# A change to a kernel

A Trainium2 kernel in raw Bass. Each change is traced through the code before it is run; then its result is given, and at the end why.

## The inputs

From the reference program:

~~~python
D_MODEL = 1024
BATCH = 1
SEQ = 512
DEPTH = 2
DEC_BATCH = 8
DEC_SEQ = 1
PAST_LEN = 2048
PAGE_SIZE = 128
MIX_WIDTH = D_MODEL
HEAD_DIM = 64
NSA_WIDTH = MIX_WIDTH // 2
NSA_HEADS = NSA_WIDTH // HEAD_DIM
NSA_KV_HEADS = 2
HEADS_PER_KV = NSA_HEADS // NSA_KV_HEADS
KV_WIDTH = NSA_KV_HEADS * HEAD_DIM
N_BRANCH = 3
CMP_STRIDE = 16
CMP_BLOCK = 2 * CMP_STRIDE
CMP_HIDDEN = HEAD_DIM
SEL_BLOCK = 64
SEL_TOPN = 16
WINDOW = 512
ROPE_THETA = 500000.0
ROPE_DIM = HEAD_DIM // 4
Q_BLOCK = 64
RWKV_WIDTH = MIX_WIDTH - NSA_WIDTH
RWKV_HEAD = 64
RWKV_HEADS = RWKV_WIDTH // RWKV_HEAD
DECAY_LORA = 64
AAA_LORA = 64
GATE_LORA = 128
NSA_PROJ = NSA_WIDTH + 6 * KV_WIDTH + N_BRANCH * NSA_HEADS
RWKV_PROJ = 3 * RWKV_WIDTH + DECAY_LORA + AAA_LORA + GATE_LORA
IN_PROJ = NSA_PROJ + RWKV_PROJ
D_FF = 2816
CONV_WIDTH = 3
NORM_EPS = 1e-6
LNX_EPS = 64e-5
NEG = -1e30
FORCED_SCORE = 1e9
kernel_name = "hybrid_nsa_rwkv7_convffn_step"
~~~

The reference program's inputs, by name, type and shape:

~~~text
x_prompt: float32 [1, 512, 1024]
x_sample: float32 [8, 1, 1024]
cache_kv: float32 [2, 160, 128, 4, 2, 64]
page_table: int32 [8, 16]
state_win: float32 [2, 8, 512, 2, 2, 64]
state_wkv: float32 [2, 8, 8, 64, 64]
state_shift: float32 [2, 8, 1792]
state_conv: float32 [2, 8, 2, 2816]
norm_mix_pre: float32 [2, 1024]
norm_mix_post: float32 [2, 1024]
norm_ffn_pre: float32 [2, 1024]
norm_ffn_post: float32 [2, 1024]
w_in: float32 [2, 1024, 3096]
w_out: float32 [2, 1024, 1024]
cmp_pe: float32 [2, 2, 32, 64]
cmp_w1: float32 [2, 2, 32, 64, 64]
cmp_w2: float32 [2, 2, 64, 64]
rwkv_mu: float32 [2, 1792]
rwkv_w0: float32 [2, 512]
rwkv_w_up: float32 [2, 64, 512]
rwkv_a0: float32 [2, 512]
rwkv_a_up: float32 [2, 64, 512]
rwkv_g_up: float32 [2, 128, 512]
rwkv_k_k: float32 [2, 512]
rwkv_k_a: float32 [2, 512]
rwkv_r_k: float32 [2, 8, 64]
rwkv_lnx_w: float32 [2, 512]
rwkv_lnx_b: float32 [2, 512]
ffn_w_up: float32 [2, 1024, 5632]
ffn_conv_w: float32 [2, 3, 2816]
ffn_conv_b: float32 [2, 2816]
ffn_w_down: float32 [2, 2816, 1024]
~~~

## The kernel

This version passes the check below. Parts that the changes do not touch are left out, as marked.

~~~python
from contextlib import ExitStack
import math
import numpy as np
import concourse.bass as bass
from concourse import mybir
F32 = mybir.dt.float32
F32R = mybir.dt.float32r
I32 = mybir.dt.int32
ALU = mybir.AluOpType
ACT = mybir.ActivationFunctionType
AX = mybir.AxisListType.X
P = 128
D_MODEL, SEQ, DEPTH, DEC, PAST, PAGE = 1024, 512, 2, 8, 2048, 128
HD, HEADS, GROUPS = 64, 8, 2
PER = HEADS // GROUPS
TOK = SEQ + DEC
HALF = TOK // 2
TQ = TOK // 4
KB = D_MODEL // P
PAGES = PAST // PAGE
N_POOL = (DEC * PAGES) + (DEC * PAGES) // 4
STRIDE, BLOCK = 16, 32
NCP = SEQ // STRIDE - 1
NCS = (PAST + 1) // STRIDE - 1
SELB = 64
NSEL = -(-(PAST + 1) // SELB)
WIN = 512
ROPE, THETA = HD // 4, 500000.0
RW = 512
RJ = RW // P
RP = 3 * RJ + 2
FF = 2816
FT = FF // P
NT = 10
CH = 64
# ... lines 36 to 40 left out
QD = DEC // 2
USLOT = 3
ACT_PAGES = 4
EPS, LNX_EPS = 1e-6, 64e-5
C_IN, N_IN = 0, NT + 1 + RP
C_OUT = N_IN
C_UP = C_OUT + KB
C_DOWN = C_UP + 2 * FT
# ... lines 49 to 55 stand in the diff
                  ("w0", RJ), ("a0", RJ), ("k_k", RJ), ("k_a", RJ), ("r_k", RJ), ("lnw", RJ),
                  ("lnb", RJ), ("cw0", FT), ("cw1", FT), ("cw2", FT), ("cb", FT)]:
# ... lines 58 to 61 left out
CONST = {}
# ... lines 63 to 72 left out
        lo, hi = CONST[name]
# ... lines 74 to 81 left out
    half = ROPE // 2
# ... lines 83 to 215 left out
        first, last = FIRST[t], FIRST[t + 1] - 1
        w, both = w * len(UNITS[first][2]), len(UNITS[first][2]) - 1
# ... lines 218 to 247 left out
        for name, engine, us in (("cmp_part", "ACT", 0.72), ("cmp_sum", "DVE", 2.3), ("cmp_tanh", "ACT", 0.53),
                                 ("cmp_h", "DVE", 0.57), ("cmp_out", "PE", 0.7), ("cmp_keep", "DVE", 0.63)):
            put(name, b, engine, us)
    for name, engine, us in (("c_scores", "PE", 1.6), ("c_max", "DVE", 0.44), ("c_exp", "ACT", 0.6), ("c_weigh", "DVE", 1.0),
                             ("c_same", "PE", 0.8), ("c_impt", "DVE", 0.8), ("c_imp", "PE", 2.6), ("c_top", "DVE", 3.9)):
# ... lines 253 to 263 left out
        for name, engine, us in (("_max", "DVE", 0.57 if kind == "win" else 1.63), ("_max_t", "PE", 0.3), ("_max_r", "DVE", 0.7), ("_max_b", "PE", 0.2),
                                 ("_nm", "DVE", 0.3), ("_exp", "ACT", 0.95 if kind == "win" else 2.0), ("_den", "PE", 0.3), ("_rr", "DVE", 1.6)):
# ... lines 266 to 288 left out
    for key, _, _, after in smp:
# ... lines 290 to 297 left out
    for key, _, _, after in smp:
# ... lines 299 to 312 left out
    smp = sample_thread()
    rows = (step_thread(), *rwkv_threads(), early_thread(), page_thread(smp), att_thread(), smp, load_thread(smp))
# ... lines 315 to 329 left out
U_WK, U_WV = 2 * DEC, 2 * DEC + 2
U_SK, U_SV = U_WV + 2, U_WV + 2 + DEC
# ... lines 332 to 338 left out
    def go(self, ins):
        self.n += 1
        ins.then_inc(self.sem, 1)
    def settle(self):
        self.eng.wait_ge(self.sem, self.n)
    def do(self, ins):
        self.go(ins)
        self.settle()
    def tell(self, sem):
        self.settle()
        self.eng.sem_inc(sem, 1)
def build(nc, I, O):
    with ExitStack() as ctx:
        def sb(name, shape, dt=F32):
            return ctx.enter_context(nc.sbuf_tensor(name, shape, dt))
        def at_bytes(name, base, floats, shape):
            return nc.alloc_sbuf_tensor_at(name, shape, F32R, offset=base + 4 * floats)
        x = sb("x", [P, KB, TOK])
        hm = sb("hm", [P, KB, TOK])
        nsa = sb("nsa", [P, NT, TOK])
# ... lines 359 to 368 stand in the diff
        state = sb("state", [P, RJ, CH])
        rstd = sb("rstd", [P, 2, HALF])
        rows = rstd[:, 1, 0:TQ]
# ... lines 372 to 383 stand in the diff
                a = a.rearrange(f"p ({' '.join(names)}) -> p {' '.join(names)}",
# ... lines 385 to 401 left out
        sq = at(KB, TOK, reset=0)
        pr = at(RP, 1 + TOK, reset=0)
# ... lines 404 to 452 left out
        sums = at(2 * GROUPS)
# ... lines 454 to 481 left out
        smp = nc.alloc_sbuf_tensor_at("smp", [P, RING * KB * P], F32, offset=ring_base)
        w1s = smp[:, 0:2048].rearrange("p (c k e) -> p c k e", c=2, k=STRIDE // 2)
        w2s = smp[:, 2048:2304].rearrange("p (c e) -> p c e", c=2)
# ... lines 485 to 492 stand in the diff
        hf = at(FT, TOK, reset=0)
        gx = at(2, 2 + TOK)
# ... lines 495 to 498 left out
        sq2 = at(KB, TOK)
        sq3 = at(KB, TOK, reset=14272 + FT * TOK)
        HS, HS_IN = 20480, 8432
        in_hi = at_bytes("in_hi", arena_base, HS_IN, [P, KB, TOK])
        in_lo = at_bytes("in_lo", arena_base, HS_IN + KB * TOK, [P, KB, TOK])
        hm_hi = at_bytes("hm_hi", arena_base, HS, [P, KB, TOK])
        hm_lo = at_bytes("hm_lo", arena_base, HS + KB * TOK, [P, KB, TOK])
        hf_lo = at_bytes("hf_lo", arena_base, 0, [P, FT, TOK])
        hf_hi = at_bytes("hf_hi", arena_base, 14272, [P, FT, TOK])
# ... lines 508 to 514 stand in the diff
                 "rope_mm rope_ok nsa_ready gate_sg w1_ready vt_mm vt_ev cmpp_mm cmpp_p cmpp_x cmpp_t cmpp_h kcp_ok at_mm pc_sub pc_exp "
                 "pc_ok pcp_ok sc_mm mx ex sc_v pt_mm pt_ev pv o_ev qpad_ok ss_mm ss_v ss_a "
                 "cmp_h cmp_act cmp_o cmp_k trig_ok phase_ok cmp_b cmp_sum staged_a staged_v w1s_ready u_used kw_new smp_done").split()
        S = {n: ctx.enter_context(nc.semaphore(n)) for n in names}
        T = {n: ctx.enter_context(nc.semaphore("rwkv_" + n)) for n in PER_SC}
        c_ready = [ctx.enter_context(nc.semaphore(f"c_ready{i}")) for i in range(USLOT)]
        SL = [{**S, **counted, **layered[l]} for l in range(DEPTH)]
        x_ok = [ctx.enter_context(nc.semaphore(f"x_ok{k}")) for k in range(KB)]
# ... lines 523 to 525 left out
        ones_ok = ctx.enter_context(nc.semaphore("ones_ok"))
        p_const = ctx.enter_context(nc.semaphore("p_const"))
        y_stored = ctx.enter_context(nc.semaphore("y_stored"))
        block = ctx.enter_context(nc.Block())
        def K(name, rows=P):
# ... lines 531 to 533 left out
            def C(name, i=None):
                lo, hi = COLS[name]
                return par[:, l, lo:hi] if i is None else par[:, l, lo + i:lo + i + 1]
# ... lines 537 to 541 left out
        def bank2(b):
            return ps[:, b:b + 2, 0:HALF]
        def halves(a):
            return a.rearrange("p (h n) -> p h n", h=2)
        def b4(i, n=SC):
# ... lines 547 to 555 stand in the diff
# ... lines 556 to 566 left out
        def load_unit(eng, kind, l, u, lo=0, hi=PAGES):
# ... lines 568 to 580 left out
            dst = slot.rearrange("p (n t) -> p n t", n=PAGES // 2 if u < U_WK else PAGES)[:, lo:]
# ... lines 582 to 584 left out
            for i, r in enumerate(regs):
                eng.dma_start(dst[:, i, :], src[l * N_POOL + r]).then_inc(done, 16)
        @block.sync
        def _(sp):
# ... lines 589 to 606 stand in the diff
                        sp.dma_start(cst[:], I["consts"]).then_inc(const_ok, 16)
                    if n == RING:
                        sp.dma_start(w1p, I["w1_pairs"][l].rearrange("p (c k e) -> p c k e", c=2, k=STRIDE // 2)).then_inc(S["w1_ready"], 16)
                        sp.dma_start(w2p, I["w2_pairs"][l].rearrange("p (c e) -> p c e", c=2)).then_inc(S["w1_ready"], 16)
                        sp.dma_start(pe_p, I["pe_pairs"][l].rearrange("p (c k h) -> p c k h", c=2, k=STRIDE // 2)).then_inc(S["w1_ready"], 16)
                        sp.dma_start(trig, I["trig"].rearrange("p (a t) -> p a t", a=2)).then_inc(S["trig_ok"], 16)
# ... lines 613 to 666 left out
        def _(pe):
            mmul = nc.tensor.matmul
            pe.wait_ge(ones_ok, 1)
            for l in range(DEPTH):
                S = SL[l]
# ... lines 672 to 725 stand in the diff
                        norm_n[0] += 1
                def norm(src):
# ... lines 728 to 734 stand in the diff
                def beside(r):
# ... lines 736 to 766 left out
                    elif r == 11:
# ... lines 768 to 776 stand in the diff
                pe.wait_ge(S["evac_v"], N_IN)
                pe.wait_ge(S["kcp_ok"], 1)
                def decay_products(n, b, ready, done):
                    pe.wait_ge(*ready)
# ... lines 781 to 960 left out
                def att(n, step):
# ... lines 962 to 993 left out
                    elif step == "values":
# ... lines 995 to 997 left out
                        cols = slice(i * P, (i + 1) * P)
                        for a, br in enumerate(brs):
# ... lines 1000 to 1002 left out
                            for k in range(t + 1):
                                at_k = slice((a * (t + 1) + k) * P, (a * (t + 1) + k + 1) * P)
# ... lines 1005 to 1010 stand in the diff
# ... lines 1011 to 1108 left out
                for side, n, step in PAIRED:
# ... lines 1110 to 1115 left out
                    else:
# ... lines 1117 to 1182 stand in the diff
                        o.go(A(gates[:, 0:NQ, :], ps[:, 6, 0:NQ * 24].rearrange("p (t n) -> p t n", n=24), ACT.Copy, scale=0.5, bias=0.5))
                        o.go(A(gates[0:DEC, NQ, :], ps[0:DEC, 6, NQ * 24:(NQ + 1) * 24], ACT.Copy, scale=0.5, bias=0.5))
                        o.tell(S["gate_ev"])
                    elif r == 1:
                        act.wait_ge(S["evac_v"], NT)
# ... lines 1188 to 1203 left out
                    elif r == 11:
                        act.wait_ge(S["cmpp_mm"], 2)
                        o.go(A(kcp, ps[:, 7, 0:NCP], ACT.Copy, scale=0.5))
# ... lines 1207 to 1216 stand in the diff
                        o.tell(S["gate_sg"])
                    act.sem_inc(S["evac_a"], 1)
# ... lines 1219 to 1221 left out
                act.wait_ge(S["evac_v"], N_IN)
                act.wait_ge(pages_ok, 1)
                def one_step(stage):
# ... lines 1225 to 1250 left out
                    elif stage == "store":
                        act.wait_ge(S["rs_out"], 1)
# ... lines 1253 to 1258 stand in the diff
                        act.wait_ge(*at_sc("x1", 1))
# ... lines 1260 to 1384 left out
                for k in range(KB):
                    if k == KB - 2:
                        split_w(C_OUT + 1)
# ... lines 1388 to 1434 stand in the diff
                S = SL[l]
                for i in range(FT):
                    pool.wait_ge(S["evac_v"], N_IN + KB + 2 * i + 1)
# ... lines 1438 to 1444 left out
        def _(dve):
            v = nc.vector
# ... lines 1447 to 1502 stand in the diff
                        scale = HD ** -0.5 if tile < 4 else 1.0
                        if r == 1:
                            dve.wait_ge(S["evac_v"], NT)
# ... lines 1506 to 1531 left out
                    elif r == 10:
                        dve.wait_ge(S["cmpp_t"], 1)
# ... lines 1534 to 1547 stand in the diff
                            dve.wait_ge(const_ok, 16)
# ... lines 1549 to 1643 left out
# ... lines 1644 to 1649 stand in the diff
# ... lines 1650 to 1946 left out
                split_w(C_OUT + 1)
# ... lines 1948 to 1970 stand in the diff
# ... lines 1971 to 1974 left out
                    o.go(v.scalar_tensor_tensor(p_, gx[:, s, 1:1 + SEQ], C("cw1", i), p_, MUL, ADD))
# ... lines 1976 to 1985 stand in the diff
                        dve.wait_ge(S["ffn_t"], FT * l + i - 1)
# ... lines 1987 to 1995 stand in the diff
                    o.do(v.tensor_tensor(halves(hf[:, i, :]), halves(cv[:, i % 2, :]), bank2(2 * (n % 3)), MUL))
# ... lines 1997 to 2009 stand in the diff
# ... lines 2010 to 2058 left out
    cols = {"mix_pre": norm_mix_pre, "mix_post": norm_mix_post, "ffn_pre": norm_ffn_pre, "ffn_post": norm_ffn_post,
            "mu": rwkv_mu, "w0": rwkv_w0, "a0": rwkv_a0, "k_k": rwkv_k_k, "k_a": rwkv_k_a,
            "r_k": arr(rwkv_r_k).reshape(DEPTH, RW), "lnw": rwkv_lnx_w, "lnb": rwkv_lnx_b,
            "cw0": conv_w[:, 0], "cw1": conv_w[:, 1], "cw2": conv_w[:, 2], "cb": ffn_conv_b}
# ... lines 2063 to 2067 left out
        "cols": np.concatenate([tiles(arr(cols[n])) for n in COLS], 2),
# ... lines 2069 to 2084 left out
    arrays, I, O = {}, {}, {}
# ... lines 2086 to 2088 left out
        I[name] = nc.dram_tensor("in_" + name, a.shape, mybir.dt.from_np(a.dtype), kind="ExternalInput").ap()
# ... lines 2090 to 2105 left out
~~~

## The check

Each version is built for the chip and then run in the instruction-level simulator with its race detector on. The run must end, and the outputs must be finite and agree with the reference within bounds. A version can fail by a data race, a semaphore race, a deadlock, NaN or inf, wrong values, a read of memory that it has not written, or a refusal by the build. The simulator fills memory that was never written with NaN and refuses most reads of bytes that still belong to an earlier tile.

## Change 1, to the kernel above

~~~diff
--- before.py
+++ after.py
@@ -49,7 +49,8 @@
 DCH = [(0, 8), (8, 16), (16, FT)]
 N_CHUNK = C_DOWN + 3 * KB
 RING = 3
-RING_HI = 2
+FRONT = 3
+KEEP = 5
 COLS = {}
 _n = 0
 for _name, _w in [("mix_pre", KB), ("mix_post", KB), ("ffn_pre", KB), ("ffn_post", KB), ("mu", RP),
@@ -359,10 +360,11 @@
         ring_base = nc.sbuf_base
         ring = sb("ring", [P, RING, KB * P])
         ring_lo = at_bytes("ring_lo", ring_base, 0, [P, RING, KB * P])
-        ring_hi = sb("ring_hi", [P, RING_HI, KB * P], F32R)
+        ring_hi = sb("ring_hi", [P, 2, KB * P], F32R)
         cst = sb("cst", [P, NCONST])
         par = sb("par", [P, DEPTH, NCOL])
         quarter = sb("quarter", [P, 4])
+        tiny = sb("tiny", [P, 2])
         cb = sb("cb", [P, 2])
         gates = sb("gates", [P, NQ + 1, 24])
         gate_s = sb("gate_s", [ROWS, 3])
@@ -372,12 +374,18 @@
         pages = sb("pages", [1, DEC * PAGES], I32)
         ones = sb("ones", [P, P])
         onesblk = sb("onesblk", [P, P])
-        ARENA = 30900
-        EXTRA = 3788
+        ARENA = 30880
+        EXTRA = 3792
         arena_base = nc.sbuf_base
         arena = sb("arena", [P, ARENA])
         extra = sb("extra", [P, EXTRA])
         where = [0]
+        extra_hi = at_bytes("extra_hi", arena_base + 4 * ARENA, 2048, [P, KB * P])
+        def w_high(l, n):
+            i = (N_CHUNK * l + n) % RING
+            return ring_hi[:, i, :] if i < 2 else extra_hi[:]
+        def w_low(l, n):
+            return ring_lo[:, (N_CHUNK * l + n) % RING, :]
         def shaped(a, shape):
             if len(shape) > 1:
                 names = "abcde"[:len(shape)]
@@ -485,8 +493,10 @@
         hid = smp[:, 2304:2560].rearrange("p (c n) -> p c n", c=2)
         part2 = smp[:, 2560:3072].rearrange("p (c g n) -> p c g n", c=2, g=GROUPS)
         cube = smp[:, 2560:2816].rearrange("p (c n) -> p c n", c=2)[:, :, 0:NCS]
-        ssel = smp[:, 1024:2048].rearrange("p (h n) -> p h n", h=2)
-        pt_s = smp[:, 0:1024].rearrange("p (h k n) -> p h k n", h=2, k=4)
+        first_out = [(N_CHUNK * l + C_OUT) % RING for l in range(DEPTH)]
+        assert max(first_out) < 2
+        ssels = [smp[:, 1024 * a:1024 * (a + 1)].rearrange("p (h n) -> p h n", h=2) for a in first_out]
+        pts = [smp[:, 1024 * (1 - a):1024 * (2 - a)].rearrange("p (h k n) -> p h k n", h=2, k=4) for a in first_out]
         swin = smp[:, 2048:2304].rearrange("p (h n) -> p h n", h=2)
         ptw = smp[:, 2304:2560].rearrange("p (h n) -> p h n", h=2)
         vo = smp[:, 2560:3072].rearrange("p (b n) -> p b n", b=QD)
@@ -508,7 +518,7 @@
         ps = ctx.enter_context(nc.psum_tensor("ps", [P, 8, 512], F32))
         layered = [{n: ctx.enter_context(nc.semaphore(f"{n}{l}")) for n in "w_used evac_a evac_v norm_h".split()} for l in range(DEPTH)]
         counted = {n: ctx.enter_context(nc.semaphore(n)) for n in
-                   ("v_own a_own p_own params norm_sq norm_mm norm_v norm_a norm_b norm_e w_hi w_lo s_hi s_lo "
+                   ("v_own a_own p_own params norm_sq norm_mm norm_root norm_inv norm_b norm_e w_hi w_lo w_early half s_hi s_lo "
                     "mixed ffn_c ffn_act ffn_h ffn_t loads_s stores rs_stored shift_stored kv_stored").split()}
         w_ready = [ctx.enter_context(nc.semaphore(f"w_ready{i}")) for i in range(RING)]
         names = ("lora_ok gate_mm gate_ev rs_x rs_act rs_lora rs_prep rs_mm rs_var rs_out gs_ready "
@@ -547,9 +557,15 @@
             return ps[:, i, 0:RJ * n].rearrange("p (j n) -> p j n", j=RJ)
         spread = [ps[:, 6 + q // 2, q % 2 * TQ:(q % 2 + 1) * TQ] for q in range(4)]
         STORES, LOADS, SPLITS = 16 * (3 + DEC), 32, 3 * KB + FT
-        landed = lambda l, n: 16 * (l * len(range(n % RING, N_CHUNK, RING)) + n // RING + 1)
+        w_landed = lambda l, n: (w_ready[(N_CHUNK * l + n) % RING], 16 * ((N_CHUNK * l + n) // RING + 1))
         MERGED = list(S.values()) + list(T.values()) + c_ready
+        squared = lambda n, k, h: 3 * KB * (n // 2) + (KB + 2 * k + h + 1 if n % 2 else k + 1)
         HALVES = [(h, slice(h * HALF, (h + 1) * HALF)) for h in range(2)]
+        EARLY = (HS - 14272) // TOK
+        def next_chunk(m):
+            return m + (FRONT if m < FRONT else 2)
+        def next_chunks(m):
+            return () if m == FRONT else (next_chunk(m),)
         def tile_done(n):
             down = n - (N_IN + KB + 2 * FT)
             return n + 1 if down < 0 else C_DOWN + 3 * (down + 1)
@@ -589,18 +605,23 @@
             for l in range(DEPTH):
                 S, before = SL[l], SL[l - 1] if l else None
                 def chunk(n):
-                    if n >= RING:
+                    if FRONT <= n < 2 * FRONT:
+                        sp.wait_ge(S["w_early"], 2 * FRONT * l + n - FRONT + 1)
+                    elif C_UP + FRONT <= n < C_UP + 2 * FRONT:
+                        sp.wait_ge(S["w_early"], 2 * FRONT * l + n - C_UP + 1)
+                    elif n >= RING:
                         sp.wait_ge(S["w_used"], n - RING + 1)
                     elif before is not None:
-                        sp.wait_ge(before["w_used"], max(m for m in range(N_CHUNK) if m % RING == n) + 1)
-                    sp.dma_start(ring[:, n % RING, :], I["w"][l, n]).then_inc(w_ready[n % RING], 16)
+                        sp.wait_ge(before["w_used"], N_CHUNK + n - RING + 1)
+                    sp.dma_start(ring[:, (N_CHUNK * l + n) % RING, :], I["w"][l, n]).then_inc(w_landed(l, n)[0], 16)
                 sp.dma_start(par[:, l, :], I["cols"][l]).then_inc(S["params"], 16)
                 for n in range(C_OUT):
-                    if l == 0 and n < 2:
-                        sp.dma_start(x[:, n, :], I["x"][n]).then_inc(x_ok[n], 16)
+                    if l == 0 and n < FRONT:
+                        for k in ((0,), (1,), (2, 3))[n]:
+                            sp.dma_start(x[:, k, :], I["x"][k]).then_inc(x_ok[k], 16)
                     chunk(n)
-                    if l == 0 and n == 1:
-                        for k in range(2, KB):
+                    if l == 0 and n == FRONT - 1:
+                        for k in range(4, KB):
                             sp.dma_start(x[:, k, :], I["x"][k]).then_inc(x_ok[k], 16)
                     if l == 0 and n == 2:
                         sp.dma_start(pages[:], I["pages"]).then_inc(pages_in, 16)
@@ -672,54 +693,73 @@
                 def w_wait(n):
                     pe.wait_ge(S["w_lo"], N_CHUNK * l + n + 1)
                 dense_n = [0]
-                def dense_tile(chunks, hi, lo, first=None, middle=None):
+                def dense_tile(chunks, hi, lo, first=None, middle=None, by_half=False):
                     b = 2 * (dense_n[0] % 3)
                     if dense_n[0] >= 3:
                         pe.wait_ge(S["evac_a"], dense_n[0] - 2)
                         pe.wait_ge(S["evac_v"], dense_n[0] - 2)
                     for ci, (n, k0, k1) in enumerate(chunks):
                         w_wait(n)
-                        for k in range(k0, k1):
-                            if middle is not None and k == KB // 2:
-                                middle()
-                            if first is not None:
-                                pe.wait_ge(S["s_lo"], SPLITS * l + first + k + 1)
-                            w = slice((k - k0) * P, (k - k0 + 1) * P)
-                            wh, wl = ring_hi[:, n % RING_HI, w], ring_lo[:, n % RING, w]
-                            for h, cols in HALVES:
-                                out = ps[:, b + h, 0:HALF]
-                                mmul(out, wh, hi[:, k, cols], start=(k == 0), stop=False)
-                                mmul(out, wh, lo[:, k, cols], start=False, stop=False)
-                                last = mmul(out, wl, hi[:, k, cols], start=False, stop=(ci == len(chunks) - 1 and k == k1 - 1))
+                        apart = by_half and ci == len(chunks) - 1
+                        for hs in ((HALVES[0:1], HALVES[1:2]) if apart else (HALVES,)):
+                            for k in range(k0, k1):
+                                if middle is not None and k == KB // 2 and hs[0][0] == 0:
+                                    middle()
+                                if first is not None:
+                                    pe.wait_ge(S["s_lo"], SPLITS * l + first + k + 1)
+                                w = slice((k - k0) * P, (k - k0 + 1) * P)
+                                wh, wl = w_high(l, n)[:, w], w_low(l, n)[:, w]
+                                for h, cols in hs:
+                                    out = ps[:, b + h, 0:HALF]
+                                    mmul(out, wh, hi[:, k, cols], start=(k == 0), stop=False)
+                                    mmul(out, wh, lo[:, k, cols], start=False, stop=False)
+                                    last = mmul(out, wl, hi[:, k, cols], start=False, stop=(ci == len(chunks) - 1 and k == k1 - 1))
+                            if apart and hs[0][0] == 0:
+                                last.then_inc(S["half"], 1)
                         last.then_inc(S["w_used"], 1)
                     dense_n[0] += 1
-                def dense_pair(n, hi, lo, first, between):
-                    banks = [2 * ((dense_n[0] + i) % 3) for i in range(2)]
-                    if dense_n[0] >= 2:
-                        pe.wait_ge(S["evac_a"], dense_n[0] - 1)
-                        pe.wait_ge(S["evac_v"], dense_n[0] - 1)
+                def dense_front(n, hi, lo, first, catch, sums):
+                    banks = [2 * ((dense_n[0] + i) % 3) for i in range(FRONT)]
+                    if dense_n[0]:
+                        pe.wait_ge(S["evac_a"], dense_n[0])
+                        pe.wait_ge(S["evac_v"], dense_n[0])
+                    def high(i, k):
+                        if k == 0:
+                            w_wait(n + i)
+                        w = slice(k * P, (k + 1) * P)
+                        for h, cols in HALVES:
+                            mmul(ps[:, banks[i] + h, 0:HALF], w_high(l, n + i)[:, w], hi[:, k, cols], start=(k == 0), stop=False)
+                            last = mmul(ps[:, banks[i] + h, 0:HALF], w_low(l, n + i)[:, w], hi[:, k, cols], start=False, stop=False)
+                        if k == KB - 1:
+                            last.then_inc(S["w_early"], 1)
+                    def low(i, k):
+                        w = slice(k * P, (k + 1) * P)
+                        for h, cols in HALVES:
+                            last = mmul(ps[:, banks[i] + h, 0:HALF], w_high(l, n + i)[:, w], lo[:, k, cols], start=False, stop=(k == KB - 1))
+                        return last
                     for k in range(KB):
                         pe.wait_ge(S["s_hi"], SPLITS * l + first + k + 1)
-                        for i, b in enumerate(banks):
-                            if k == 0:
-                                w_wait(n + i)
-                            wh, wl = ring_hi[:, (n + i) % RING_HI, k * P:(k + 1) * P], ring_lo[:, (n + i) % RING, k * P:(k + 1) * P]
-                            for h, cols in HALVES:
-                                mmul(ps[:, b + h, 0:HALF], wh, hi[:, k, cols], start=(k == 0), stop=False)
-                                mmul(ps[:, b + h, 0:HALF], wl, hi[:, k, cols], start=False, stop=False)
-                    between()
-                    for i, b in enumerate(banks):
-                        for k in range(KB):
+                        for i in range(FRONT - 1):
+                            high(i, k)
+                        for earlier in range(0 if k == catch else k, k + 1 if k >= catch else k):
+                            high(FRONT - 1, earlier)
+                    sums()
+                    for k in range(KEEP):
+                        pe.wait_ge(S["s_lo"], SPLITS * l + first + k + 1)
+                        for i in range(FRONT):
+                            low(i, k)
+                    norm_spread()
+                    for i in range(FRONT):
+                        for k in range(KEEP, KB):
                             pe.wait_ge(S["s_lo"], SPLITS * l + first + k + 1)
-                            wh = ring_hi[:, (n + i) % RING_HI, k * P:(k + 1) * P]
-                            for h, cols in HALVES:
-                                last = mmul(ps[:, b + h, 0:HALF], wh, lo[:, k, cols], start=False, stop=(k == KB - 1))
+                            last = low(i, k)
                         last.then_inc(S["w_used"], 1)
-                    dense_n[0] += 2
+                    dense_n[0] += FRONT
                 norm_n = [4 * l]
                 def norm_part(src, k):
-                    pe.wait_ge(S["norm_sq"], KB * norm_n[0] + k + 1)
                     for q, r in enumerate(QROWS):
+                        if q % 2 == 0:
+                            pe.wait_ge(S["norm_sq"], squared(norm_n[0], k, q // 2))
                         last = mmul(ps[r, 6, 0:TQ], ones[:, 0:QR], src[:, k, q * TQ:(q + 1) * TQ], start=(k == 0), stop=(k == KB - 1))
                     if k == KB - 1:
                         last.then_inc(S["norm_mm"], 1)
@@ -728,7 +768,7 @@
                     for k in range(KB):
                         norm_part(src, k)
                 def norm_spread():
-                    pe.wait_ge(S["norm_a"], norm_n[0])
+                    pe.wait_ge(S["norm_inv"], norm_n[0])
                     for q, out in enumerate(spread):
                         last = mmul(out, quarter[:, q:q + 1].to_broadcast((P, P)), rows, start=True, stop=True)
                     last.then_inc(S["norm_b"], 1)
@@ -768,9 +808,9 @@
                         pe.wait_ge(S["cmpp_h"], 1)
                         mmul(ps[:, 7, 0:NCP], w2p[:, 0, :], hip[:, 0, :], start=True, stop=True)
                         mmul(ps[0:NCP, 7, P:2 * P], hip[:, 1, :], w2p[:, 1, :], start=True, stop=True).then_inc(S["cmpp_mm"], 1)
-                dense_pair(0, in_hi, in_lo, 0, lambda: norm(sq))
-                for m in range(2, N_IN):
-                    dense_tile([(m, 0, KB)], in_hi, in_lo, middle=norm_spread if m == 2 else None)
+                dense_front(0, in_hi, in_lo, 0, 1 if l else 3, lambda: norm(sq))
+                for m in range(FRONT, N_IN):
+                    dense_tile([(m, 0, KB)], in_hi, in_lo)
                     if m > NT:
                         beside(m - NT - 1)
                 pe.wait_ge(S["evac_a"], N_IN)
@@ -1005,6 +1045,7 @@
                                 for g, r in enumerate(rows):
                                     last = mmul(ps[r, 7, cols], vt[:, br, k, r], ppt[:, g, at_k], start=False, stop=(br == 1 and k == t))
                         last.then_inc(S["pv"], 1)
+                ssel, pt_s = ssels[l], pts[l]
                 def sample(step, n):
                     if step == "chunks":
                         b, half, c, part = n[0], n[1] // 4, n[1] // 2 % 2, n[1] % 2
@@ -1117,66 +1158,71 @@
                         (rwkv if side == "rwkv" else att)(n, step)
                 pe.wait_ge(S["mixed"], l + 1)
                 for m in range(KB):
-                    dense_tile([(C_OUT + m, 0, KB)], hm_hi, hm_lo, KB if m == 0 else None)
-                    if m >= 2:
-                        norm_part(sq2, m - 2)
-                norm_part(sq2, KB - 2)
+                    dense_tile([(C_OUT + m, 0, KB)], hm_hi, hm_lo, KB if m == 0 else None,
+                               middle=(lambda k=m - 1: norm_part(sq2, k)) if m else None, by_half=m == KB - 1)
                 norm_part(sq2, KB - 1)
                 norm_spread()
-                dense_pair(C_UP, hm_hi, hm_lo, 2 * KB, lambda: norm(sq2))
-                for m in range(2, 2 * FT):
-                    dense_tile([(C_UP + m, 0, KB)], hm_hi, hm_lo, middle=norm_spread if m == 2 else None)
+                dense_front(C_UP, hm_hi, hm_lo, 2 * KB, 1, lambda: norm(sq2))
+                for m in range(FRONT, 2 * FT):
+                    dense_tile([(C_UP + m, 0, KB)], hm_hi, hm_lo)
                 for m in range(KB):
-                    dense_tile([(C_DOWN + 3 * m + i, a, b) for i, (a, b) in enumerate(DCH)], hf_hi, hf_lo, 3 * KB if m == 0 else None)
-                    if m >= 2:
-                        norm_part(sq3, m - 2)
-                norm_part(sq3, KB - 2)
+                    dense_tile([(C_DOWN + 3 * m + i, a, b) for i, (a, b) in enumerate(DCH)], hf_hi, hf_lo, 3 * KB if m == 0 else None,
+                               middle=(lambda k=m - 1: norm_part(sq3, k)) if m else None, by_half=m == KB - 1)
                 norm_part(sq3, KB - 1)
                 norm_spread()
         @block.scalar
         def _(act):
             A = nc.scalar.activation
             o = Order(act, counted["a_own"])
+            def table_for(f):
+                o.do(A(tiny[0:1, 1:2], tiny[0:1, 0:1], f))
+            act.wait_ge(ones_ok, 1)
+            table_for(ACT.Sqrt)
             for l in range(DEPTH):
                 S, C, before = SL[l], columns(l), SL[l - 1] if l else None
                 n_dense = [0]
                 def norm_root(n):
-                    act.wait_ge(S["norm_v"], 4 * l + n)
-                    o.do(A(rows, rows, ACT.Sqrt))
-                    o.tell(S["norm_a"])
+                    act.wait_ge(S["norm_mm"], 4 * l + n)
+                    A(rows, ps[:, 6, 0:TQ], ACT.Sqrt, bias=tiny[:, 0:1]).then_inc(S["norm_root"], 1)
+                def norm_out(n):
                     act.wait_ge(S["norm_b"], 4 * l + n)
-                    o.go(A(rstd[:, 0, :], ps[:, 6, 0:HALF], ACT.Copy))
-                    o.tell(S["norm_e"])
-                def evac(dst):
-                    n = n_dense[0]
-                    act.wait_ge(S["w_used"], tile_done(n))
-                    A(dst, ps[:, 2 * (n % 3), 0:HALF], ACT.Copy).then_inc(S["evac_a"], 1)
-                    n_dense[0] += 1
+                    A(rstd[:, 0, :], ps[:, 6, 0:HALF], ACT.Copy).then_inc(S["norm_e"], 1)
                 def split_w(*chunks):
                     for n in chunks:
-                        if n < N_CHUNK:
-                            act.wait_ge(w_ready[n % RING], landed(l, n))
-                            if n >= RING_HI:
-                                act.wait_ge(S["w_used"], n - RING_HI + 1)
-                            elif before is not None:
-                                act.wait_ge(before["w_used"], max(m for m in range(N_CHUNK) if m % RING_HI == n) + 1)
-                            A(ring_hi[:, n % RING_HI, :], ring[:, n % RING, :], ACT.Copy).then_inc(S["w_hi"], 1)
+                        if l + n // N_CHUNK < DEPTH:
+                            act.wait_ge(*w_landed(l, n))
+                            if n >= RING:
+                                act.wait_ge(S["w_used"], n - RING + 1)
+                            A(w_high(l, n), ring[:, (N_CHUNK * l + n) % RING, :], ACT.Copy).then_inc(S["w_hi"], 1)
                 def split_s(dst, src, k):
                     A(dst[:, k, :], src[:, k, :], ACT.Copy).then_inc(S["s_hi"], 1)
-                def scaled_split(dst, g, sq_dst, ready):
-                    for k in range(KB):
-                        act.wait_ge(*ready(k))
-                        A(dst[:, k, :], x[:, k, :], ACT.Copy, scale=C(g, k)).then_inc(S["s_hi"], 1)
-                        A(sq_dst[:, k, :], x[:, k, :], ACT.Square).then_inc(S["norm_sq"], 1)
-                def tile_squares(dst, src, k, done):
-                    act.wait_ge(S["evac_a"], done + k + 1)
-                    act.wait_ge(S["evac_v"], done + k + 1)
-                    A(dst[:, k, :], src[:, k, :], ACT.Square).then_inc(S["norm_sq"], 1)
+                def scaled_split(dst, g, sq_dst, ready, chunks):
+                    for k in range(KB + 1):
+                        if k < KB:
+                            if k in chunks:
+                                split_w(chunks[k])
+                            act.wait_ge(*ready(k))
+                            A(dst[:, k, :], x[:, k, :], ACT.Copy, scale=C(g, k)).then_inc(S["s_hi"], 1)
+                        if k:
+                            A(sq_dst[:, k - 1, :], x[:, k - 1, :], ACT.Square).then_inc(S["norm_sq"], 1)
+                def evac_squared(dst, sq_dst, m, last):
+                    n = n_dense[0]
+                    act.wait_ge(*((S["w_used"], tile_done(n)) if m < KB - 1 else (S["half"], last)))
+                    A(sq_dst[:, m, 0:HALF], ps[:, 2 * (n % 3), 0:HALF], ACT.Square).then_inc(S["norm_sq"], 1)
+                    A(dst[:, m, 0:HALF], ps[:, 2 * (n % 3), 0:HALF], ACT.Copy).then_inc(S["evac_a"], 1)
+                    act.wait_ge(S["w_used"], tile_done(n))
+                    A(sq_dst[:, m, HALF:TOK], ps[:, 2 * (n % 3) + 1, 0:HALF], ACT.Square).then_inc(S["norm_sq"], 1)
+                    n_dense[0] += 1
                 act.wait_ge(S["params"], 16 * (l + 1))
-                split_w(0, 1)
-                if before is not None:
+                if before is None:
+                    split_w(0)
+                    scaled_split(in_hi, "mix_pre", sq, lambda k: (x_ok[k], 16), {1: 1, 4: 2})
+                else:
+                    split_w(1)
                     act.wait_ge(S["stores"], STORES * l)
-                scaled_split(in_hi, "mix_pre", sq, lambda k: (x_ok[k], 16) if before is None else (before["norm_h"], KB + k + 1))
+                    scaled_split(in_hi, "mix_pre", sq, lambda k: (before["norm_h"], KB + k + 1), {0: 2})
+                norm_root(1)
+                norm_out(1)
                 def beside(r):
                     if r == 0:
                         act.wait_ge(S["gate_mm"], 1)
@@ -1207,10 +1253,8 @@
                         o.go(A(vcp[0:NCP, :], ps[0:NCP, 7, P:2 * P], ACT.Copy, scale=0.5))
                         o.tell(S["kcp_ok"])
                 for m in range(N_IN):
-                    if m + 2 < N_IN:
-                        split_w(m + 2)
-                    if m == 0:
-                        norm_root(1)
+                    if next_chunk(m) < N_IN:
+                        split_w(*next_chunks(m))
                     if m == NT:
                         act.wait_ge(S["evac_v"], NT + 1)
                         o.go(A(gate_rows[0:24, :], gate_rows[0:24, :], ACT.Tanh, scale=0.5))
@@ -1253,6 +1297,7 @@
                         act.dma_start(O["wkv_s"][l].rearrange("p (a b c) -> p a b c", a=RJ, b=DEC), ss).then_inc(S["rs_stored"], 16)
                         act.dma_start(O["shift"][l].rearrange("p (a b) -> p a b", a=RP), pr[:, :, SEQ:SEQ + 1 + DEC]).then_inc(S["shift_stored"], 16)
                 wide_copy = lambda dst, b, n=2 * RJ * CH: o.go(A(dst, ps[:, b, 0:n], ACT.Copy))
+                ssel, pt_s = ssels[l], pts[l]
                 def rwkv(sc, stage):
                     at_sc = lambda name, n: (T[name], PER_SC[name] * sc + n)
                     if stage == "tanh":
@@ -1388,47 +1433,45 @@
                     split_s(hm_hi, hm, k)
                 act.wait_ge(S["shift_stored"], 16 * (l + 1))
                 for m in range(KB):
-                    if m < KB - 1:
-                        split_w(C_OUT + m + 2)
-                    evac(hf[:, m, 0:HALF])
-                    if m:
-                        tile_squares(sq2, hf, m - 1, N_IN)
-                tile_squares(sq2, hf, KB - 1, N_IN)
+                    split_w(C_OUT + m + 2)
+                    evac_squared(hf, sq2, m, 2 * l + 1)
                 norm_root(2)
-                split_w(C_UP + 1)
-                scaled_split(hm_hi, "ffn_pre", sq2, lambda k: (S["norm_h"], k + 1))
+                scaled_split(hm_hi, "ffn_pre", sq2, lambda k: (S["norm_h"], k + 1), {0: C_UP + 2})
+                norm_root(3)
+                norm_out(3)
+                table_for(ACT.Gelu_apprx_tanh)
                 for m in range(2 * FT):
-                    split_w(C_UP + m + 2)
-                    if m == 0:
-                        norm_root(3)
+                    split_w(*(C_UP + c for c in next_chunks(m)))
                     i = m // 2
                     n_dense[0] += 1
                     act.sem_inc(S["evac_a"], 1)
                     if m % 2:
                         continue
+                    if 1 <= i <= EARLY:
+                        act.wait_ge(S["ffn_h"], FT * l + i)
+                        split_s(hf_hi, hf, i - 1)
                     act.wait_ge(S["ffn_c"], FT * l + i + 1)
                     o.go(A(cv[:, i % 2, :], cv[:, i % 2, :], ACT.Gelu_apprx_tanh))
                     o.tell(S["ffn_act"])
                 act.wait_ge(S["w_used"], C_DOWN)
-                for k in range(FT):
+                for k in range(EARLY, FT):
                     act.wait_ge(S["ffn_h"], FT * l + k + 1)
                     split_s(hf_hi, hf, k)
+                table_for(ACT.Sqrt)
                 for m in range(KB):
-                    split_w(*(C_DOWN + 3 * m + i for i in (2, 3, 4)))
-                    evac(hm[:, m, 0:HALF])
-                    if m:
-                        tile_squares(sq3, hm, m - 1, N_IN + KB + 2 * FT)
-                tile_squares(sq3, hm, KB - 1, N_IN + KB + 2 * FT)
+                    split_w(*(C_DOWN + 3 * m + i for i in ((2, 3, 4) if m < KB - 1 else (2, 3))))
+                    evac_squared(hm, sq3, m, 2 * l + 2)
                 norm_root(4)
         @block.gpsimd
         def _(pool):
             g = nc.gpsimd
             g.memset(ones[:], 1.0 / D_MODEL).then_inc(p_const, 1)
             g.memset(quarter[:], 0.0).then_inc(p_const, 1)
-            pool.wait_ge(p_const, 2)
+            g.memset(tiny[:], EPS).then_inc(p_const, 1)
+            pool.wait_ge(p_const, 3)
             for q, r in enumerate(QROWS):
                 g.memset(quarter[r, q:q + 1], 1.0 / QR).then_inc(p_const, 1)
-            pool.wait_ge(p_const, 6)
+            pool.wait_ge(p_const, 7)
             pool.sem_inc(ones_ok, 1)
             o = Order(pool, counted["p_own"])
             for l in range(DEPTH):
@@ -1447,56 +1490,61 @@
             MUL, ADD, SUB, MAX = ALU.mult, ALU.add, ALU.subtract, ALU.max
             LD = -math.exp(-0.5)
             o = Order(dve, counted["v_own"])
+            n_split = [0, 0]
             for l in range(DEPTH):
                 S, C, before = SL[l], columns(l), SL[l - 1] if l else None
                 n_dense = [0]
                 def norm_inv(n):
-                    dve.wait_ge(S["norm_mm"], 4 * l + n)
-                    o.do(v.tensor_scalar(rows, ps[:, 6, 0:TQ], EPS, None, ADD))
-                    o.do(v.reciprocal(rows, rows))
-                    o.tell(S["norm_v"])
+                    dve.wait_ge(S["norm_root"], 4 * l + n)
+                    v.reciprocal(rows, rows).then_inc(S["norm_inv"], 1)
                 def norm_out(n):
                     dve.wait_ge(S["norm_b"], 4 * l + n)
                     o.do(v.tensor_copy(rstd[:, 1, :], ps[:, 7, 0:HALF]))
-                    dve.wait_ge(S["norm_e"], 4 * l + n)
+                    dve.wait_ge(S["norm_e"], 2 * l + (n + 1) // 2)
                 rs = rstd[:].rearrange("p h n -> p (h n)")
-                def evac(dst):
+                def evac(dst, m, norm):
                     n = n_dense[0]
-                    dve.wait_ge(S["w_used"], tile_done(n))
-                    v.tensor_copy(dst, ps[:, 2 * (n % 3) + 1, 0:HALF]).then_inc(S["evac_v"], 1)
+                    dve.wait_ge(S["norm_sq"], squared(4 * l + norm - 1, m, 1))
+                    v.tensor_copy(dst[:, m, HALF:TOK], ps[:, 2 * (n % 3) + 1, 0:HALF]).then_inc(S["evac_v"], 1)
                     n_dense[0] += 1
                 def evac_scaled(dst, rows=P):
                     n = n_dense[0]
                     dve.wait_ge(S["w_used"], tile_done(n))
                     v.tensor_tensor(halves(dst), bank2(2 * (n % 3))[0:rows], halves(rs)[0:rows], MUL).then_inc(S["evac_v"], 1)
                     n_dense[0] += 1
-                n_split = [N_CHUNK * l, SPLITS * l]
                 def split_w(*chunks):
                     for n in chunks:
-                        if n < N_CHUNK:
+                        if l + n // N_CHUNK < DEPTH:
                             n_split[0] += 1
                             dve.wait_ge(S["w_hi"], n_split[0])
-                            r = ring[:, n % RING, :]
-                            v.tensor_tensor(ring_lo[:, n % RING, :], r, ring_hi[:, n % RING_HI, :], SUB).then_inc(S["w_lo"], 1)
+                            v.tensor_tensor(w_low(l, n), ring[:, (N_CHUNK * l + n) % RING, :], w_high(l, n), SUB).then_inc(S["w_lo"], 1)
                 def split_s(dst, src, hi, blocks, first=0):
                     for k in range(first, blocks):
                         n_split[1] += 1
                         dve.wait_ge(S["s_hi"], n_split[1])
                         v.tensor_tensor(dst[:, k, :], src[:, k, :], hi[:, k, :], SUB).then_inc(S["s_lo"], 1)
-                def scaled_lo(dst, g, hi):
-                    for k in range(KB):
+                def scaled_lo(dst, g, hi, blocks, first=0):
+                    for k in range(first, blocks):
                         n_split[1] += 1
                         dve.wait_ge(S["s_hi"], n_split[1])
                         v.scalar_tensor_tensor(dst[:, k, :], x[:, k, :], C(g, k), hi[:, k, :], MUL, SUB).then_inc(S["s_lo"], 1)
                 dve.wait_ge(S["params"], 16 * (l + 1))
+                if before is None:
+                    split_w(0, 1)
+                    scaled_lo(in_lo, "mix_pre", in_hi, 3)
+                    split_w(2)
+                    scaled_lo(in_lo, "mix_pre", in_hi, KEEP, 3)
+                else:
+                    dve.wait_ge(S["stores"], STORES * l)
+                    scaled_lo(in_lo, "mix_pre", in_hi, KEEP)
+                norm_inv(1)
+                scaled_lo(in_lo, "mix_pre", in_hi, KB, KEEP)
                 half_of = par[:, l, COLS["w0"][0]:COLS["a0"][1]]
                 o.go(v.tensor_scalar(half_of, half_of, 0.5, None, MUL))
                 o.go(v.tensor_scalar(C("k_a"), C("k_a"), 0.5, None, MUL))
-                split_w(0, 1)
-                if before is not None:
-                    dve.wait_ge(S["stores"], STORES * l)
-                scaled_lo(in_lo, "mix_pre", in_hi)
-                norm_inv(1)
+                norm_out(1)
+                o.go(v.memset(pr[:, :, 0:1], 0.0))
+                o.go(v.memset(state[:], 0.0))
                 def beside(r):
                     if 1 <= r <= 7:
                         tile = ROPED[r - 1]
@@ -1534,14 +1582,12 @@
                         o.go(v.scalar_tensor_tensor(hip, cube_p, 1.0, hip, ADD, MUL))
                         o.tell(S["cmpp_h"])
                 for m in range(N_IN):
-                    if m + 2 < N_IN:
-                        split_w(m + 2)
-                    if m == 0:
-                        norm_out(1)
-                        o.go(v.memset(pr[:, :, 0:1], 0.0))
-                        o.go(v.memset(state[:], 0.0))
+                    if m >= FRONT and next_chunk(m) < N_IN:
+                        split_w(*next_chunks(m))
                     if m < NT:
                         evac_scaled(nsa[:, m, :])
+                        if m < FRONT:
+                            split_w(*next_chunks(m))
                     elif m == NT:
                         evac_scaled(gate_rows[0:24, :], 24)
                         if l == 0:
@@ -1644,6 +1690,7 @@
                 eye8 = eye.unsqueeze(1).to_broadcast((P, 2 * RJ, CH))
                 z8, w8, q8 = (a.rearrange("p c j t -> p (c j) t") for a in (zz, ww, qq))
                 bank8 = lambda b: ps[:, b, :].rearrange("p (a t) -> p a t", t=CH)
+                ssel, pt_s = ssels[l], pts[l]
                 def rwkv(sc, stage):
                     at_sc = lambda name, n: (T[name], PER_SC[name] * sc + n)
                     bt, kt, y = (spent(sc, n) for n in range(3))
@@ -1948,23 +1995,25 @@
                 split_s(hm_lo, hm, hm_hi, KB, KB - 2)
                 dve.wait_ge(S["shift_stored"], 16 * (l + 1))
                 for m in range(KB):
-                    if m < KB - 1:
-                        split_w(C_OUT + m + 2)
-                    evac(hf[:, m, HALF:TOK])
-                def add_normed(src, g):
+                    split_w(C_OUT + m + 2)
+                    evac(hf, m, 2)
+                def add_normed(src, g, i, chunk):
+                    dve.wait_ge(S["evac_a"], n_dense[0])
+                    dve.wait_ge(S["norm_b"], 4 * l + i)
                     n = o.n
                     for k in range(KB + 1):
                         if k < KB:
-                            o.go(v.scalar_tensor_tensor(src[:, k, :], src[:, k, :], C(g, k), rs, MUL, MUL))
+                            o.go(v.scalar_tensor_tensor(halves(src[:, k, :]), halves(src[:, k, :]), C(g, k), bank2(6), MUL, MUL))
                         if k:
                             dve.wait_ge(S["v_own"], n + k)
                             v.tensor_tensor(x[:, k - 1, :], x[:, k - 1, :], src[:, k - 1, :], ADD).then_inc(S["norm_h"], 1)
+                        if k == 2:
+                            split_w(chunk)
                 norm_inv(2)
-                split_w(C_UP + 1)
-                norm_out(2)
-                add_normed(hf, "mix_post")
-                scaled_lo(hm_lo, "ffn_pre", hm_hi)
+                add_normed(hf, "mix_post", 2, C_UP + 2)
+                scaled_lo(hm_lo, "ffn_pre", hm_hi, KEEP)
                 norm_inv(3)
+                scaled_lo(hm_lo, "ffn_pre", hm_hi, KB, KEEP)
                 o.do(v.memset(gx[:, :, 0:2], 0.0))
                 dve.wait_ge(S["loads_s"], LOADS * (l + 1))
                 def conv(i):
@@ -1976,10 +2025,10 @@
                     o.do(v.scalar_tensor_tensor(s_, cprev[:, i, 1, :], C("cw1", i), s_, MUL, ADD))
                     o.go(v.scalar_tensor_tensor(cv[:, s, :], gx[:, s, 2:2 + TOK], C("cw2", i), cv[:, s, :], MUL, ADD))
                     o.tell(S["ffn_c"])
+                norm_out(3)
                 for i in range(FT):
-                    split_w(C_UP + 2 * i + 2)
-                    if i == 0:
-                        norm_out(3)
+                    if 2 * i >= FRONT:
+                        split_w(*(C_UP + c for c in next_chunks(2 * i)))
                     n = n_dense[0]
                     dve.wait_ge(S["w_used"], tile_done(n))
                     if i >= 2:
@@ -1987,9 +2036,13 @@
                     o.go(v.tensor_tensor(halves(gx[:, i % 2, 2:2 + TOK]), bank2(2 * (n % 3)), halves(rs), MUL))
                     o.tell(S["evac_v"])
                     n_dense[0] += 1
+                    if 2 * i < FRONT:
+                        split_w(*(C_UP + c for c in next_chunks(2 * i)))
                     conv(i)
+                    if 1 <= i <= EARLY:
+                        split_s(hf_lo, hf, hf_hi, i, i - 1)
                     n = n_dense[0]
-                    split_w(C_UP + 2 * i + 3)
+                    split_w(*(C_UP + c for c in next_chunks(2 * i + 1)))
                     dve.wait_ge(S["ffn_act"], FT * l + i + 1)
                     o.do(v.tensor_tensor(cv[:, i % 2, :], cv[:, i % 2, :], rs, MUL))
                     dve.wait_ge(S["w_used"], tile_done(n))
@@ -1997,13 +2050,13 @@
                     dve.sem_inc(S["evac_v"], 1)
                     dve.sem_inc(S["ffn_h"], 1)
                     n_dense[0] += 1
-                split_s(hf_lo, hf, hf_hi, FT)
+                split_s(hf_lo, hf, hf_hi, FT, EARLY)
                 for m in range(KB):
-                    split_w(*(C_DOWN + 3 * m + i for i in (2, 3, 4)))
-                    evac(hm[:, m, HALF:TOK])
+                    split_w(*(C_DOWN + 3 * m + i for i in ((2, 3, 4) if m < KB - 1 else (2, 3))))
+                    evac(hm, m, 4)
                 norm_inv(4)
-                norm_out(4)
-                add_normed(hm, "ffn_post")
+                split_w(N_CHUNK + 1)
+                add_normed(hm, "ffn_post", 4, N_CHUNK + 2)
 HEAD_ORDER = [g * PER + i for i in range(PER) for g in range(GROUPS)]
 def tiles(a):
     return np.swapaxes(a.reshape(a.shape[:-1] + (-1, P)), -1, -2)
~~~

### Trace

1. Hunks in order.
- Constants: `RING_HI` goes; `FRONT = 3`, `KEEP = 5`.
- SBUF: `ring_hi` two slots, new `tiny`, `ARENA` 30880, `EXTRA` 3792, `extra_hi` as third high slot; slots are `(N_CHUNK*l+n) % RING`.
- `ssels`/`pts` placed per layer in `smp`, which lies over `ring`.
- Semaphores `norm_root`, `norm_inv`, `w_early`, `half` replace `norm_v`, `norm_a`; helpers `w_landed`, `squared`, `EARLY`, `next_chunk(s)`.
- SP: chunk waits on `w_early`; x loads regrouped.
- PE: `by_half`, `dense_front` (banks 0 to 5), `norm_part` in the middle of a tile (bank 6).
- ACT: Sqrt from bank 6, `table_for`, `evac_squared`, early `split_s`.
- Pool: memset of `tiny`, `p_const` 3 and 7.
- DVE: `evac` waits on `norm_sq`; `add_normed` reads `bank2(6)`; split order changed.

2. Numbers. RP = 14, N_IN = C_OUT = 25, C_UP = 33, C_DOWN = 77, N_CHUNK = 101. 101 % 3 = 2, so layer 1 starts at slot 2. `first_out` = [25 % 3, 126 % 3] = [1, 0]; the assert holds. EARLY = 6208 // 520 = 11. `w_landed(1,0)`: slot 2, 16·(33+1); global chunks 2, 5, …, 101 are 34 loads, which agrees.

3. Address of `extra_hi`. `at_bytes` gives offset `arena_base + 4*ARENA + 4*2048`. `extra` is allocated after `arena`; 30880·4 = 123520 is a multiple of 32, so `extra_hi` covers floats 2048 to 3071 of the 3792 in `extra`. The lines that carve `extra` among other users are left out. Slot 2 is first written by `split_w(2)`, last in the input phase by chunk 23 (read until `w_used` 24), then by chunk 26 in the ACT output loop at m = 0, after `shift_stored`. The SBUF total shrinks by 20 − 4 − 2 = 14 floats.

4. Split counts. ACT layer 0: 0, 1, 2; loop m = 0, 1, 2 gives 3, 4, 5; m = 3 gives nothing; m = 4 gives 6, up to m = 22 giving 24. Chunks 25, 26 come from the older lines; the loop gives 27 to 34; `{0: C_UP+2}` gives 35; up loop 36, 37, 38, none, 39 (m = 4), up to m = 43 giving 33+45 = 78. Down loop: 79, 80, 81, …, m = 7 gives 100 and 101 (layer 1 chunk 0). Layer 1 then splits 1 and 2. DVE: same order, with `N_CHUNK+1` after `norm_inv(4)` and `N_CHUNK+2` inside `add_normed`. ACT splits global 102 after `norm_root(4)` and global 103 at k = 0 before waiting `before["norm_h"]`; DVE needs 103 at k = 2, and it depends only on `before["w_used"]` 101 and the load. No cycle. For layer 1 the test `l + n // N_CHUNK < DEPTH` drops 101 to 103.

5. Ring reuse. SP chunk 3 waits `w_early` 1, given by the last `high(0, 7)` matmul, which reads `w_low`; `low` reads only `w_high`. Matmuls complete in program order, as the Trainium skill page "TensorE: Matmul & The Clock Gate" states, so the slot is free. ACT overwrites `w_high` slot 0 only after `w_used` 1, posted after `low(0, 7)`. Counts: 3 per front, two fronts; chunk 36 waits 36−33+1 = 4; layer 1 chunk 3 waits 7. For layer 1, n = 1 and 2, ACT has no `w_used` wait, yet `w_landed` follows SP's `before["w_used"]` ≥ 101+n−2, which covers the slot's previous chunk. With catch = 3, `high(2, ·)` runs 0..3 at k = 3, then one per k: eight in all.

6. `norm_sq` counts. Per layer 8+16+8+16 = 48. `squared(0,k,·)` = k+1; `squared(1,k,h)` = 8+2k+h+1; `squared(2,·)` = 24+k+1; `squared(3,0,0)` = 33; n = 4 gives 49. All match ACT's increments. Quarters 0, 1 lie in half 0, quarters 2, 3 in half 1. `middle` runs once per down tile, since k = 4 lies only in chunk (0, 8). DVE `evac(…, m, 2)` waits `squared(4l+1, m, 1)`, so its read of the odd bank follows ACT's Square of that bank.

7. Last tile by halves. `half` counts 1, 2, 3, 4, matching `2l+1`, `2l+2`. ACT reads bank b while PE writes bank b+1: different banks. In the down tile `start=(k == 0)` fell in chunk 0 for both banks. `evac_a` is posted by the Copy before the half-1 Square, but PE reuse also waits `evac_v`, which follows that Square. In `evac_squared` Square and Copy only read PSUM.

8. Bank 6 and `rows`. `norm_root` reads all 128 partitions of `ps[:, 6, 0:TQ]`, as the old `tensor_scalar` did; bias `tiny[:, 0:1]` is ordered by `ones_ok`. Then `norm_inv`, then `norm_spread` overwriting bank 6: ordered. Sqrt then reciprocal equals the old value. Does norm 3 overwrite bank 6 while `add_normed` reads it? `norm_part(sq2, 0)` waits for Square of x[0]; `dense_front` first passes `s_hi` for k = 7, which needs `norm_h` 8, posted after `v_own` covers all eight reads. Closed, likewise for layer 1 norm 1. `rows` aliases `rstd[:, 1, 0:TQ]`: ACT's `norm_root(2)` writes it; the earlier readers of `rs` end at `evac_v` 25, which ACT waits for; readers in omitted lines are not visible. `norm_root(4)` follows `ffn_h` 22. `norm_root(3)` overwrites `rows` read by spread 2: `norm_mm` 3 follows it on PE. DVE `norm_out` writes after `norm_b`. `norm_e` is 2l+1, 2l+2, matching two ACT posts a layer.

9. Bank 6 at norm 4 parts and norm 2 parts. `norm_part(sq3, 0)` follows many `evac_v` waits after `norm_out(3)`. `norm_part(sq2, 0)` follows `mixed`. Spread 1 precedes `evac_scaled` 0, and ACT `norm_out(1)` precedes `split_w(3)`; DVE's splits before `norm_inv(1)` wait only on `s_hi` and `w_hi`, all posted before `norm_root`. No cycle.

10. Early hf splits. `hf_hi` blocks 0..10 cover 14272 to 19992, below HS = 20480 where `hm_hi` lives. `hf_lo` at 0 overlays `hf` in place; block i−1 waits `s_hi`, which follows `ffn_h`. `gx` from 11440 plus `cv` and `sq2` placements are partly left out; `sq2 = at(KB, TOK)` likely begins near 14272, and its last reader is norm 3, long before `ffn_h` 1. ACT at i waits `ffn_h` i, needing `ffn_act` i, already told; DVE waits `s_hi` after `conv(i)`. ACT's preceding `split_w` for m = 2i needs `w_used` 2i tiles back, available.

11. Removed waits. `tile_squares` took `evac_a` waits with it; `add_normed` now waits `evac_a` ≥ n_dense (33, 85), covering ACT's half-0 Copy. DVE's own half-1 `tensor_copy` into `hf[:, 7]` posts `evac_v`, and DVE never waits on it before `add_normed` reads `src`. Before, ACT waited `evac_v` ahead of the Square, which led through `norm_mm` back to DVE. Now the chain `norm_sq` → `norm_mm` → `norm_root` → `norm_b` starts from PSUM squares. PE waits `evac_v` only to n−2: tile 32 waits 30, covering blocks up to m = 4 (`evac_v` 25+m+1). ACT `split_w` and `w_hi` carry nothing later. However `norm_inv(2)` is a later DVE instruction whose completion is awaited via `norm_b`; the Trainium skill page "PSUM — Partial Sum Buffer" gives VectorE a strict FIFO queue and "VectorE: DVE Perf Modes" states that one intervening DVE op removes the stale read. The wait on that later completion orders the copies.

12. `table_for` uses `o.do` on `tiny[0:1, 1:2]`, ordered against itself. The `half_of` and `k_a` scalings keep `o.go`; the memsets of `pr[:, :, 0:1]` over `sq` follow `norm_b`. Chunk 25 loads into slot `first_out`, which now holds `ssel`, slot for slot as the omitted SP waits expect.

13. Weighing. No certain fault was found; counts, slots and cycles close. The riskiest new accesses are `add_normed` reading DVE's copies (closed by `dve.wait_ge(S["norm_b"], 4 * l + i)` behind `norm_inv`) and `extra_hi`, whose neighbours are unseen. A race there is possible; the forecast is a pass.

Verdict before the run: it passes the check (chance of passing: 62 in 100).

### Result

The version passed the check.

## Why change 1 passed

A near version failed with a data race:

~~~text
PsumBankConflict: PSUM bank conflict (core 0): Activation READ(ps) and the earlier DVE READ(ps) both use PSUM bank 3, partitions 0-31, and nothing orders them: the earlier instruction is DVE instruction #706 and engine Activation is only synchronized with DVE instructions through #704.
Prior Instruction I-29672 : DVE TensorCopy wait:S[w_used0]>=26 out=[dt.float32@arena_set+260:[[30880, 128], [1, 260]]] in=[dt.float32@ps_set+1536:[[4096, 128], [1, 260]]]  update:S[evac_v0]++1
[cut]
~~~

From that version to this one (the hunks that bear on the fault; 8 others are left out):

~~~diff
--- before.py
+++ after.py
@@ -560,4 +560,5 @@
         w_landed = lambda l, n: (w_ready[(N_CHUNK * l + n) % RING], 16 * ((N_CHUNK * l + n) // RING + 1))
         MERGED = list(S.values()) + list(T.values()) + c_ready
+        squared = lambda n, k, h: 3 * KB * (n // 2) + (KB + 2 * k + h + 1 if n % 2 else k + 1)
         HALVES = [(h, slice(h * HALF, (h + 1) * HALF)) for h in range(2)]
         EARLY = (HS - 14272) // TOK
@@ -1200,9 +1206,11 @@
                         if k:
                             A(sq_dst[:, k - 1, :], x[:, k - 1, :], ACT.Square).then_inc(S["norm_sq"], 1)
-                def evac_squared(dst, sq_dst, m):
+                def evac_squared(dst, sq_dst, m, last):
                     n = n_dense[0]
+                    act.wait_ge(*((S["w_used"], tile_done(n)) if m < KB - 1 else (S["half"], last)))
+                    A(sq_dst[:, m, 0:HALF], ps[:, 2 * (n % 3), 0:HALF], ACT.Square).then_inc(S["norm_sq"], 1)
+                    A(dst[:, m, 0:HALF], ps[:, 2 * (n % 3), 0:HALF], ACT.Copy).then_inc(S["evac_a"], 1)
                     act.wait_ge(S["w_used"], tile_done(n))
-                    A(halves(sq_dst[:, m, :]), bank2(2 * (n % 3)), ACT.Square).then_inc(S["norm_sq"], 1)
-                    A(dst[:, m, 0:HALF], ps[:, 2 * (n % 3), 0:HALF], ACT.Copy).then_inc(S["evac_a"], 1)
+                    A(sq_dst[:, m, HALF:TOK], ps[:, 2 * (n % 3) + 1, 0:HALF], ACT.Square).then_inc(S["norm_sq"], 1)
                     n_dense[0] += 1
                 act.wait_ge(S["params"], 16 * (l + 1))
@@ -1495,8 +1503,8 @@
                     dve.wait_ge(S["norm_e"], 2 * l + (n + 1) // 2)
                 rs = rstd[:].rearrange("p h n -> p (h n)")
-                def evac(dst):
+                def evac(dst, m, norm):
                     n = n_dense[0]
-                    dve.wait_ge(S["w_used"], tile_done(n))
-                    v.tensor_copy(dst, ps[:, 2 * (n % 3) + 1, 0:HALF]).then_inc(S["evac_v"], 1)
+                    dve.wait_ge(S["norm_sq"], squared(4 * l + norm - 1, m, 1))
+                    v.tensor_copy(dst[:, m, HALF:TOK], ps[:, 2 * (n % 3) + 1, 0:HALF]).then_inc(S["evac_v"], 1)
                     n_dense[0] += 1
                 def evac_scaled(dst, rows=P):
@@ -1989,5 +1997,5 @@
                 for m in range(KB):
                     split_w(C_OUT + m + 2)
-                    evac(hf[:, m, HALF:TOK])
+                    evac(hf, m, 2)
                 def add_normed(src, g, i, chunk):
                     dve.wait_ge(S["evac_a"], n_dense[0])
@@ -2046,5 +2054,5 @@
                 for m in range(KB):
                     split_w(*(C_DOWN + 3 * m + i for i in ((2, 3, 4) if m < KB - 1 else (2, 3))))
-                    evac(hm[:, m, HALF:TOK])
+                    evac(hm, m, 4)
                 norm_inv(4)
                 split_w(N_CHUNK + 1)
~~~

The change has ACT take the squares for norms 2 and 4 straight from PSUM. This puts a second reader on the odd bank that DVE evacuates. The Trainium skill page "PSUM — Partial Sum Buffer" states the rule: two engines on one bank and quadrant at once collide, reads against reads included.

In the near version ACT squared `bank2(2 * (n % 3))`, both banks, while DVE copied the odd bank. Both engines waited only on `w_used`. For the first output tile, n = 25, the banks are 2 and 3 and `tile_done(25)` = 26. This matches the message: bank 3, a DVE TensorCopy waiting `S[w_used0]>=26`, offset 1536 = 3·512. The message names the second reader only as an Activation read of bank 3. Of the two ACT instructions printed for that tile, the Copy reads bank 2 alone and the Square reads banks 2 and 3.

The passing version orders the pair with `dve.wait_ge(S["norm_sq"], squared(4 * l + norm - 1, m, 1))`. For l = 0, norm 2, m = 0 the value is 8+0+1+1 = 10. ACT's increments are eight from `scaled_split`, the half-0 Square as 9, and the odd-bank Square as 10. That Square follows `act.wait_ge(S["w_used"], tile_done(n))`, so DVE also follows the matmuls. PE reuses the banks only after `evac_v`, which follows both reads. For these tiles the kernel before the change had one reader per bank: ACT even, DVE odd. A chip run: not run.

The trace in hindsight. Step 6 decided it: DVE's `evac` waits `squared(4l+1, m, 1)`, behind ACT's Square of the odd bank. Step 13 did not rank that access among the riskiest, though the near version failed there.

Step 10 is false at "`w_used` 2i tiles back". `split_w` waits `n - RING + 1`; for chunk C_UP+2i+2 (m = 2i, from m = 4 on) that is C_UP+2i, tile m−1.

Step 3 is false at "chunk 26 in the ACT output loop at m = 0, after `shift_stored`": that loop begins with chunk `C_OUT + m + 2` = 27, and chunk 26 comes from `split_w(C_OUT + 1)` at `k == KB - 2`, before the wait on `shift_stored`. Step 4 is false at "depends only on": ACT also passes `act.wait_ge(S["stores"], STORES * l)` before it splits global chunk 103, and the lines that post `stores` are left out.

Steps 3, 8, 10 and 12 rested on left-out lines (`extra`'s users, readers of `rs`, `sq2`'s place, SP waits). The pass settles these and step 11's same-engine order for the simulator only.

To carry over. When a change gives a PSUM bank a second reading engine, check that one engine's read waits for the other's read of that bank, directly or through a later increment that follows it, and recount the wait value. A shared wait on the matmul's semaphore does not order two readers.
